# A change to a kernel

A Trainium2 kernel in Tile. Each change is traced through the code before it is run; then its result is given, and at the end why.

## The inputs

From the reference program:

~~~python
D_MODEL = 1024
BATCH = 1
SEQ = 1024
DEPTH = 1
N_META = 16
GRID_W = 64
M_HEADS = 4
M_DV = 256
M_DK = 128
M_INNER = M_HEADS * M_DV
M_CONV = 3
M_CHUNK = 64
NA_HEADS = 8
NA_DH = 64
NA_INNER = NA_HEADS * NA_DH
NA_WIN_H_MAX = 8
NA_WIN_W = 16
NA_SEG_W = NA_WIN_W
NA_REGION_W = 2 * NA_WIN_W
N_BRANCH = 2
D_FF = 4 * D_MODEL
EPS = 1e-6
NEG_LOG_GATE = -1e9
OFF_MX = 0
OFF_MO = OFF_MX + M_INNER
OFF_MG = OFF_MO + M_INNER
OFF_Q = OFF_MG + 4 * M_HEADS
OFF_K = OFF_Q + NA_INNER
OFF_V = OFF_K + NA_INNER
OFF_G = OFF_V + NA_INNER
D_IN_PROJ = OFF_G + N_BRANCH * D_MODEL
kernel_name = "hybrid_mlstm_natten_block"
_first_inputs = setup_inputs
_narrow_inputs = setup_inputs
~~~

The reference program's inputs, by name, type and shape:

~~~text
x: float32 [1, 1024, 1024]
meta_tokens: float32 [16, 1024]
norm1_g: float32 [1024]
w_in: float32 [1024, 5648]
mlstm_conv_w: float32 [3, 1, 1024]
mlstm_conv_b: float32 [1024]
mlstm_wq: float32 [4, 256, 128]
mlstm_wk: float32 [4, 256, 128]
mlstm_gate_b: float32 [4, 4]
mlstm_norm_g: float32 [4, 256]
mlstm_skip: float32 [1024]
na_q_norm_g: float32 [64]
na_k_norm_g: float32 [64]
na_rpb: float32 [8, 15, 31]
na_meta_bias: float32 [8, 16]
w_branch_a: float32 [1024, 1024]
w_branch_b: float32 [512, 1024]
w_out: float32 [1024, 1024]
norm2_g: float32 [1024]
w_ff1: float32 [1024, 4096]
w_ff2: float32 [4096, 1024]
~~~

## The kernel

This version passes the check below. Parts that the changes do not touch are left out, as marked.

~~~python
from collections import deque
from contextlib import ExitStack
import numpy as np
import concourse.bass as bass
import concourse.tile as tile
from concourse import mybir
F32 = mybir.dt.float32
F32R = mybir.dt.float32r
AF = mybir.ActivationFunctionType
OP = mybir.AluOpType
PSUM = bass.MemoryType.PSUM
DRAM = bass.MemoryType.DRAM
D = 1024
S = 1024
NM = 16
L = S + NM
KC = 8
EPS = 1e-6
BIG = 1e30
NB3 = ((0, 256), (256, 384), (640, 400))
NB2 = ((NM, 512), (NM + 512, 512))
REG0 = (0, 8, 24, 32)
NSLOT = 44
FILL = (
# ... lines 25 to 34 left out
GS, GL = 6, 8
KB, FF = 2, 9
D2 = 2
NP_ = 2
AH1, AH2, NE1, NE2, ZH, BULK = 5, 2, 1, 5, 11, 3.0
TCARGS = dict(schedule_with_timeline_sim=True)
C_G1, C_G2, C_CW, C_CB, C_NG, C_SK, C_GQ, C_GK, C_GB, NCOL = 0, 8, 16, 40, 48, 56, 64, 65, 66, 67
K_ID, K_ON, K_CM, NCON = 0, 128, 256, 288
class Filler:
    def __init__(self):
        self.jobs = deque()
        self.done = set()
        self.debt = 0.0
        self.left = 0.0
        self.weight = 0.0
    def add(self, name, gen, cost):
        self.jobs.append((name, gen))
        self.left += cost
    def plan(self, weight):
        self.weight = weight
    def _step(self):
        name, gen = self.jobs[0]
        try:
            c = next(gen)
        except StopIteration:
            self.jobs.popleft()
            self.done.add(name)
            return 0.0
        self.left -= c
        return c
    def fill(self, us):
        self.debt += us
        while self.debt > 0 and self.jobs:
            self.debt -= self._step()
        if not self.jobs:
            self.debt = 0.0
    def share(self, w):
        us = self.left * min(1.0, w / max(self.weight, 1e-9))
        self.weight -= w
        self.fill(us)
    def need(self, name):
        while name not in self.done:
            self._step()
        self.debt = min(self.debt, 0.0)
class Load:
    def __init__(self):
        self.t = {"V": 0.0, "S": 0.0, "G": 0.0, "P": 0.0}
    def add(self, kind, ns):
        if kind == "P":
            self.t["P"] += ns
        else:
            self.t[kind] = max(self.t[kind], self.t["P"]) + ns
    def pick(self, options):
        return min(options, key=lambda o: max(self.t[o[0]], self.t["P"]) + o[1])
class Eng:
    FAST = ("tensor_copy", "tensor_scalar", "memset")
    def __init__(self, eng, kind, load):
        self._e, self._k, self._l = eng, kind, load
    def __getattr__(self, name):
        fn = getattr(self._e, name)
# ... lines 95 to 112 left out
class Weights:
    def __init__(self, nc, slot, raw, ahead, hi, lo):
        self.nc, self.slot, self.raw, self.ahead = nc, slot, raw, ahead
        self.hi, self.lo = hi, lo
        self.srcs = []
        self.raws = {}
        self.parts = {}
        self.n_dma = 0
        self.n_split = 0
    def add(self, src, n):
        self.srcs.append((src, n))
        return len(self.srcs) - 1
    def load_to(self, i):
        while self.n_dma <= min(i, len(self.srcs) - 1):
            src, n = self.srcs[self.n_dma]
            t = self.raw(f"wr{self.n_dma}")
            dst = t[:, 0:n * src.shape[-1]]
            if n > 1:
                dst = dst.rearrange("p (a b) -> p a b", a=n)
            self.nc.sync.dma_start(dst, src)
            self.raws[self.n_dma] = (t, n * src.shape[-1])
            self.n_dma += 1
    def split_to(self, i):
        while self.n_split <= min(i, len(self.srcs) - 1):
            j = self.n_split
            self.load_to(j + self.ahead)
            t, w = self.raws.pop(j)
            h = self.slot(f"wh{j}", F32R)
            l = self.slot(f"wl{j}", F32R)
            self.hi(h[:, 0:w], t[:, 0:w])
            self.lo(l[:, 0:w], t[:, 0:w], h[:, 0:w], 0.5)
            self.parts[j] = (h, l)
            self.n_split += 1
    def get(self, i, ahead=1):
        self.split_to(i + ahead)
        return self.parts.pop(i)
def build(tc, A, taps=None):
    nc = tc.nc
    taps = taps or {}
    load = Load()
    V, SC, GP, PE = (Eng(e, k, load) for e, k in ((nc.vector, "V"), (nc.scalar, "S"), (nc.gpsimd, "G"), (nc.tensor, "P")))
    dma = nc.sync.dma_start
    ctx = ExitStack()
    def tap(name, ap):
        if name in taps:
            dma(taps[name], ap)
    cp = ctx.enter_context(tc.tile_pool(name="const", bufs=1))
    sp = ctx.enter_context(tc.tile_pool(name="slots", bufs=NSLOT))
    psg = ctx.enter_context(tc.tile_pool(name="psg", bufs=2, space=PSUM))
    psx = ctx.enter_context(tc.tile_pool(name="psx", bufs=6, space=PSUM))
    dp = ctx.enter_context(tc.tile_pool(name="scratch", bufs=1, space=DRAM))
    qp = ctx.enter_context(tc.tile_pool(name="tiny", bufs=8))
    def slot(name, dt=F32):
        return sp.tile([128, L], dt, name=name, tag="S")
    def bank(name="x"):
        return psx.tile([128, 512], F32, name=name, tag="x")
    def gbank(name="g"):
        return psg.tile([128, 512], F32, name=name, tag="g")
    def tiny(n=1, name="tn"):
        return qp.tile([128, 8], F32, name=name, tag="tiny")[:, 0:n]
    def free(ap):
        n = 1
        for d in ap.shape[1:]:
            n *= d
        return n
    def copy(out, src, psum=False):
        n = free(out)
        k = load.pick([("V", 65 + n * (1.1 if psum else 0.55)), ("S", 90 + n * 0.85)])[0]
        if k == "V":
            V.tensor_copy(out, src)
        else:
            SC.copy(out, src)
    def either(n, bulk):
        return V if load.pick([("V", 65 + n * 1.15), ("G", (100 + n * 2.3) * bulk)])[0] == "V" else GP
    def rest(out, src, part, bulk=1.0):
        either(free(out), bulk).tensor_sub(out, src, part.bitcast(F32))
    def mm3(out, ah, al, bh, bl, first, last):
        PE.matmul(out, ah, bh, start=first, stop=False)
        PE.matmul(out, ah, bl, start=False, stop=False)
        PE.matmul(out, al, bh, start=False, stop=last)
    cols = cp.tile([128, NCOL], F32, name="cols")
    con = cp.tile([128, NCON], F32, name="con")
# ... lines 195 to 198 left out
    def load_x(t):
        if t == 0:
            dma(xt[0][NM:128, 0:D], A["x"][0:128 - NM, :])
            dma(xt[0][0:NM, 0:D], A["meta"])
        else:
            dma(xt[t][0:rows[t], 0:D], A["x"][t * 128 - NM:t * 128 - NM + rows[t], :])
# ... lines 205 to 211 left out
    ones_r = cp.tile([128, 128], F32R, name="ones_r")
    SC.copy(ones_r, con[:, K_ON:K_ON + 128])
    eps_t = cp.tile([128, 1], F32, name="eps")
    V.memset(eps_t, EPS)
    warm = cp.tile([128, 1], F32, name="warm")
    SC.activation(warm, eps_t, AF.Sqrt)
    def col(i):
        return cols[:, i:i + 1]
    F = Filler()
    W = Weights(nc, slot, slot, 1, copy, rest)
    def wcol(src, c0, kc, width=128):
        return W.add(src[:, c0:c0 + width].rearrange("(k p) c -> p k c", p=128), kc)
    def rstd(out, ss, n, p=128):
        m = ss.shape[-1]
        v = tiny(m, "rv")[0:p]
        a = tiny(m, "ra")[0:p]
        r = tiny(m, "rr")[0:p]
        V.tensor_scalar(v, ss, 1.0 / n, EPS, OP.mult, OP.add)
        SC.activation(a, v, AF.Sqrt)
        V.reciprocal(r, a)
        V.tensor_tensor(a, r, r, OP.mult)
        V.tensor_tensor(a, a, v, OP.mult)
        V.tensor_scalar(a, a, -0.5, 1.5, OP.mult, OP.add)
        V.tensor_tensor(out, r, a, OP.mult)
    w_in = A["w_in"]
    OFF_MO, OFF_MG, OFF_Q, OFF_K, OFF_V, OFF_G = 1024, 2048, 2064, 2576, 3088, 3600
# ... lines 238 to 260 left out
    ss = cp.tile([128, 16], F32, name="ss1")
    rs = cp.tile([128, 16], F32, name="rs1")
    junk = slot("junk")
    def norm1(t):
        p = rows[t]
        x_, s_, r_ = xt[t][0:p, 0:D], ss[0:p, t:t + 1], rs[0:p, t:t + 1]
        SC.activation(junk[0:p, 0:D], x_, AF.Square, accum_out=s_)
        rstd(r_, s_, D, p)
        V.tensor_scalar(x_, x_, r_, None, OP.mult)
    def transpose_group(ts):
        o = slice(ts[0] * 128, ts[-1] * 128 + rows[ts[-1]])
        n = o.stop - o.start
        for k in range(KC):
            pt = bank("pt")
            for t in ts:
                c = t * 128 - o.start
                PE.transpose(pt[:, c:c + rows[t]], xt[t][0:rows[t], k * 128:(k + 1) * 128], ident[0:rows[t], 0:rows[t]])
            g = col(C_G1 + k)
            SC.activation(xh[k][:, o], pt[:, 0:n], AF.Identity, scale=g)
            V.scalar_tensor_tensor(xl[k][:, o], pt[:, 0:n], g, xh[k][:, o].bitcast(F32), OP.mult, OP.subtract)
# ... lines 281 to 292 left out
    for src, dst in ((0, 0), (4, 64), (8, 32), (12, 96)):
        src, dst = slice(src, src + 4), slice(dst, dst + 4)
# ... lines 295 to 297 left out
    def gemm_block(wh, wl, n0, n, ks=KC, act=(xh, xl), off=0):
        ps = gbank()[:, 0:n]
        m = slice(n0 - off, n0 - off + n)
        for k in range(ks):
            c = slice(k * 128, (k + 1) * 128)
            mm3(ps, wh[:, c], wl[:, c], act[0][k][:, m], act[1][k][:, m], k == 0, k == ks - 1)
            yield 3 * n * 0.000422
        return ps
    def gemm_in(wi, blocks, evac, ks=KC, act=(xh, xl), off=0, ahead=1):
        wh, wl = W.get(wi, ahead)
        for b, (n0, n) in enumerate(blocks):
            ps = yield from gemm_block(wh, wl, n0, n, ks, act, off)
            evac(b, n0, n, ps)
    def run(gen):
        while True:
            try:
                next(gen)
            except StopIteration as e:
                return e.value
    xm = {}
    def job_xm(j):
        xm[j] = slot(f"xm{j}")
        yield from gemm_in(w_mx[j], NB3, lambda b, n0, n, ps: copy(xm[j][:, n0:n0 + n], ps, True))
    tmo = {}
    def job_mo(j):
        tmo[j] = slot(f"tmo{j}")
        yield from gemm_in(w_mo[j], NB2, lambda b, n0, n, ps: SC.activation(
            tmo[j][:, n0 - NM:n0 - NM + n], ps, AF.Tanh, scale=0.5))
    msp = ExitStack()
    mp = msp.enter_context(tc.tile_pool(name="m", bufs=2))
    masks = mp.tile([128, 256], F32, name="masks", bufs=1)
    R = 36
# ... lines 330 to 337 left out
        ts = ((2, 3, 4), (5, 6, 7, 8), ())[b]
# ... lines 339 to 349 left out
    tm = mp.tile([128, 8, 4, 2, 4], F32, name="tm", bufs=1)
    kam = mp.tile([NM, 4], F32, name="kam", bufs=1)
    decb = mp.tile([128, 8, 8], F32, name="decb", bufs=1)
    rowd = dp.tile([8, S], F32, name="rowd")
    decd = dp.tile([8, 8], F32, name="decd")
    yad = dp.tile([8, 128, S], F32, name="yad")
    def gate_math():
# ... lines 357 to 359 left out
        ch = lambda t, p=slice(0, R): t[p, NM:L].rearrange("p (c t) -> p c t", t=128)
# ... lines 361 to 379 left out
        sc = mp.tile([R, 4, 8], F32, name="gsc", bufs=1)
# ... lines 381 to 396 left out
        dm = mp.tile([R, 1], F32, name="dm", bufs=1)
# ... lines 398 to 417 left out
    LI, WI, KA, GI = 0, 1, 2, 3
    def conv(u, e):
        j = 2 * u + e
        x_, c_ = xm[j], slot(f"xc{j}")
        SC.activation(c_, x_, AF.Identity, scale=col(C_CW + 8 + j), bias=col(C_CB + j))
        V.scalar_tensor_tensor(c_[:, 1:L], x_[:, 0:L - 1], col(C_CW + j), c_[:, 1:L], OP.mult, OP.add)
        V.scalar_tensor_tensor(c_[:, 0:L - 1], x_[:, 1:L], col(C_CW + 16 + j), c_[:, 0:L - 1], OP.mult, OP.add)
        t_ = slot(f"xt{j}")
        SC.activation(t_, c_, AF.Tanh, scale=0.5)
        V.scalar_tensor_tensor(c_, t_, 1.0, c_, OP.add, OP.mult)
        sx[j] = c_
    def conv_split(u, e):
        j = 2 * u + e
        h_, l_ = slot(f"xch{j}", F32R), slot(f"xcl{j}", F32R)
        copy(h_, sx[j])
        rest(l_, sx[j], h_)
        xcs[u, e] = h_, l_
    va = lambda t: t.rearrange("p (c e) -> p c e", c=4)
    xcs = {}
    def head_a(u, after_conv=lambda: None):
        wr = mp.tile([128, 4, 128], F32, name="wqkr", tag="wqkr", bufs=1)
# ... lines 439 to 447 left out
        wqk = mp.tile([128, 1024], F32R, name="wqk", tag="wqk", bufs=1)
# ... lines 449 to 453 left out
        vm = mp.tile([NM, 2, 260], F32R, name="vmm", tag="vmm", bufs=1)
# ... lines 455 to 495 left out
    def head_b(u, xc, wv, vh, vl, vm, qk_):
        qh, ql, kf = qk_
        kh, kl = slot(f"kh{u}", F32R), slot(f"kl{u}", F32R)
# ... lines 499 to 506 left out
        kt = mp.tile([128, 1024], F32, name="kt", tag="kt", bufs=1)
# ... lines 508 to 515 left out
        kmh = mp.tile([NM, 128], F32R, name="kmh", tag="kmh", bufs=1)
        kml = mp.tile([NM, 128], F32R, name="kml", tag="kml", bufs=1)
# ... lines 518 to 545 left out
        def kw(d, c):
            h_ = mp.tile([128, 128], F32R, name="kwh", tag=f"kwh{d}")
            l_ = mp.tile([128, 128], F32R, name="kwl", tag=f"kwl{d}")
            s = tm[:, c, KA, d, u:u + 1]
            src = kt[:, c * 128:(c + 1) * 128]
            SC.activation(h_, src, AF.Copy, scale=s)
            V.scalar_tensor_tensor(l_, src, s, h_.bitcast(F32), OP.mult, OP.subtract)
            return h_, l_
        def state(d, cprev, ps, c):
            c_ = mp.tile([128, 260], F32, name="C", tag=f"C{d}")
            if cprev is None:
                V.tensor_copy(c_[:, 0:258], ps[:, 0:258])
            else:
                V.scalar_tensor_tensor(c_[:, 0:258], cprev[:, 0:258], decb[:, d * 4 + u, c:c + 1], ps[:, 0:258],
                                       OP.mult, OP.add)
            h_ = mp.tile([128, 260], F32R, name="Ch", tag=f"Ch{d}")
            l_ = mp.tile([128, 260], F32R, name="Cl", tag=f"Cl{d}")
            copy(h_[:, 0:258], c_[:, 0:258])
            rest(l_[:, 0:258], c_[:, 0:258], h_[:, 0:258], 1.0)
            return c_, h_, l_
# ... lines 566 to 569 left out
        C = [state(0, None, pu, 0), None]
        kws = [kw(0, 0), kw(1, 7)]
        seen = [False] * 8
        ssh = mp.tile([128, 8], F32, name="ssh", tag="ssh")
        rsh = mp.tile([128, 8], F32, name="rsh", tag="rsh")
        def finish(cs):
            for c in cs:
                jk = mp.tile([128, 256], F32, name="jk", tag="jk", bufs=1)
                SC.activation(jk, hv[c // 4][:, c % 4], AF.Square, accum_out=ssh[:, c:c + 1])
            for c in (cs[0], cs[2]):
                rstd(rsh[:, c:c + 2], ssh[:, c:c + 2], 256)
            for c in cs:
                V.tensor_scalar(hv[c // 4][:, c % 4], hv[c // 4][:, c % 4], rsh[:, c:c + 1], None, OP.mult)
        def finish2(cs):
            for e in range(2):
                j = 2 * u + e
                pt = bank("pt")
                for i, c in enumerate(cs):
                    PE.transpose(pt[:, i * 128:(i + 1) * 128], hv[c // 4][:, c % 4, e * 128:(e + 1) * 128], ident)
                for i in (0, 2):
                    n0 = cs[i] * 128
                    o = ya[j][:, n0:n0 + 256]
                    V.scalar_tensor_tensor(o, pt[:, i * 128:i * 128 + 256], col(C_NG + j), o, OP.mult, OP.add)
                    V.scalar_tensor_tensor(o, tmo[j][:, n0:n0 + 256], 1.0, o, OP.add, OP.mult)
        for i in range(8):
# ... lines 595 to 619 left out
            for d in range(2):
                n_ = mp.tile([128, 258], F32, name="nn", tag=f"nn{d}")
# ... lines 622 to 664 left out
        def end():
            finish2((0, 1, 6, 7))
            for j in (2 * u, 2 * u + 1):
                dma(yad[j], ya[j])
                tap(f"ya{j}", ya.pop(j))
        return end
    rpbd = dp.tile([4, 16, 8, 480], F32, name="rpbd")
    mbias = cp.tile([128, 8, NM], F32, name="mbias")
# ... lines 673 to 685 left out
    NAT = {}
    def job_na(u):
        qf = slot(f"nqf{u}")
        yield from gemm_in(w_q[u], NB2, lambda b, n0, n, ps: copy(qf[:, n0 - NM:n0 - NM + n], ps, True),
                           ahead=1)
        kf = slot(f"nkf{u}")
        yield from gemm_in(w_k[u], NB3, lambda b, n0, n, ps: copy(kf[:, n0:n0 + n], ps, True),
                           ahead=1)
        NAT[u] = (qf, kf)
    def split_v(ps, out):
        src = ps.rearrange("p (b h c) -> p b h c", h=2, c=64)
        out = out.rearrange("p (b e c) -> p b e c", e=4, c=64)
        hi = out[:, :, 0:4:3, :]
        copy(hi, src, True)
        V.tensor_sub(out[:, :, 1:3, :], src, hi.bitcast(F32))
# ... lines 701 to 719 left out
        SC.activation(sk, sk, AF.Ln, scale=1.0 / 64, bias=eps_t)
        GP.tensor_copy(sq[:, S:L], sk[:, 0:NM])
        SC.activation(sq, sq, AF.Exp, scale=-0.5)
        SC.activation(sk, sk, AF.Exp, scale=-0.5)
        for _ in range(6):
# ... lines 725 to 728 left out
        for h_ in range(2):
# ... lines 730 to 748 left out
    LOC, MET = (NM, 0), (0, 384)
    tiles = [(u, s_, h_) for u in range(4) for s_ in range(4) for h_ in range(2)]
    vreg, smat, pts, vmeta, kreg = {}, {}, {}, {}, {}
    def s0(i):
        u, s_, h_ = tiles[i]
        qs, k2, kl, vf = NAT[u]
        if h_ == 0:
            kreg[u, s_] = NP.tile([128, 2, 544], F32R, name="kreg", tag="kreg", bufs=KB)
# ... lines 757 to 783 left out
    def s1(i):
        P = PT_[i % NP_]
# ... lines 786 to 800 left out
    def s2(i):
        u, s_, h_ = tiles[i]
        vf = NAT[u][-1]
        if i % 8 == 0:
            vt = NP.tile([128, 128], F32, name="vt")
# ... lines 806 to 810 left out
            vm = NP.tile([128, 256], F32R, name="vm", tag="vm", bufs=2)
# ... lines 812 to 814 left out
        if h_ == 0:
# ... lines 816 to 820 left out
            v_ = NP.tile([128, 1024], F32R, name="vreg", tag="vreg", bufs=2)
            split_v(pv, v_)
            vreg[u, s_] = v_
        P = PT_[i % NP_]
# ... lines 825 to 836 left out
    def two(t, c, d):
        return t[:, 0:1024].rearrange("p (b q) -> p b q", q=128)[:, c:c + d + 1:d, :]
    def s3(i):
        u, s_, h_ = tiles[i]
# ... lines 841 to 858 left out
        lo_ = NP.tile([128, 256], F32, name="plo", tag="plo", bufs=2)
# ... lines 860 to 866 left out
    GE = 16 * 0.65
    GX = 24 * 1040 * 0.000422
    gated = dp.tile([8, 128, S], F32, name="gated")
    ga = {}
    def job_gb(j):
        g_ = slot(f"gb{j}")
        yield from gemm_in(w_gb[j], NB2, lambda b, n0, n, ps: SC.activation(
            g_[:, n0 - NM:n0 - NM + n], ps, AF.Tanh, scale=0.5))
        dma(gated[j], g_[:, 0:S])
    def job_ga(j):
        def ev(b, n0, n, ps):
            if j % 2 == 0:
                ga[j // 2, b] = slot(f"ga{j}{b}")
            SC.activation(ga[j // 2, b][:, (j % 2) * 512:(j % 2) * 512 + 512], ps, AF.Tanh, scale=0.5)
        yield from gemm_in(w_ga[j], NB2, ev)
# ... lines 882 to 914 left out
    NP = nsp.enter_context(tc.tile_pool(name="nap", bufs=1))
    KR = NP.tile([128, 2, 544], F32R, name="kr")
    GP.memset(KR[64:128, 0].bitcast(F32), 0.0)
    GP.memset(KR[0:64, 1].bitcast(F32), 0.0)
    BT = [NP.tile([128, 2, 400], F32, name=f"bt{i}") for i in range(2)]
    PT_ = [NP.tile([128, 2, 528], F32, name=f"P{i}") for i in range(NP_)]
# ... lines 921 to 925 left out
    for i in range(n + D2 + 1):
# ... lines 927 to 935 left out
        if i < n:
            s1(i)
        F.share(1)
        if 0 <= i - D2 - 1 < n:
# ... lines 940 to 948 left out
    LP = ctx.enter_context(tc.tile_pool(name="late", bufs=1))
    W.raw = lambda name: LP.tile([128, 1024], F32, name=name, tag="wr", bufs=3)
    W.ahead = 2
    def late(name, dt=F32):
        return LP.tile([128, 1024], dt, name=name, tag="r", bufs=7)
    share_gp = [1.0]
    def lo(e):
        return slice(e * 512, e * 512 + 512)
    def sub(out, a, b):
        either(free(out), share_gp[0]).tensor_sub(out, a, b)
    def add(out, a, b):
        either(free(out), share_gp[0]).tensor_add(out, a, b)
    def hilo(src, name):
        h_, l_ = slot(name + "h", F32R), slot(name + "l", F32R)
        SC.copy(h_[:, 0:S], src[:, 0:S])
        rest(l_[:, 0:S], src[:, 0:S], h_[:, 0:S], share_gp[0])
        return h_, l_
    gbd = dp.tile([4, 2, 128, 1024], F32, name="gbd")
    ybs = []
    for j in range(8):
        if f"ga{j}" not in F.done:
            F.add(f"ga{j}", job_ga(j), GE)
    for u in range(4):
        F.fill(12)
        ybs.append(hilo(yb[u], f"yb{u}"))
    while F.jobs:
        F.fill(12)
    gb = {}
    def load_gb(p):
        for h_ in range(2):
            gb[p, h_] = slot(f"gbq{p}{h_}")
            dma(gb[p, h_][:, 0:1024].rearrange("p (e t) -> p e t", e=2),
                gated[2 * p:2 * p + 2, :, h_ * 512:h_ * 512 + 512].rearrange("e p t -> p e t"))
    def ev_b(j):
        def ev(b, n0, n, ps):
            o = gb[j // 2, b][:, lo(j % 2)]
            V.scalar_tensor_tensor(o, o, 1.0, ps, OP.add, OP.mult)
            if j % 2 == 1:
                dma(gbd[j // 2, b], gb.pop((j // 2, b))[:, 0:1024])
        return ev
    ASIDE = {1: "A11", 2: "A12", 3: "S4", 4: "A22", 5: "S1", 6: "S2", 7: "S3"}
    def s_parts(q, z, name):
        s1 = [slot(f"{name}s1{i}") for i in range(2)]
        for i in range(2):
            add(s1[i][:, 0:S], q[1, i][:, 0:S], q[1, 2 + i][:, 0:S])
            z["S1", i] = hilo(s1[i], f"{name}s1{i}")
        yield
        for i in range(2):
            a11, a21 = q[0, i], q[1, i]
            sub(a21[:, 0:S], a11[:, 0:S], a21[:, 0:S])
            sub(a11[:, 0:S], s1[i][:, 0:S], a11[:, 0:S])
            z["S2", i] = hilo(a11, f"{name}s2{i}")
        yield
        for i in range(2):
            z["S3", i] = hilo(q[1, i], f"{name}s3{i}")
        yield
        for i in range(2):
            z["A22", i] = hilo(q[1, 2 + i], f"{name}a22{i}")
        yield
        for i in range(2):
            sub(q[0, 2 + i][:, 0:S], q[0, 2 + i][:, 0:S], q[0, i][:, 0:S])
            z["S4", i] = hilo(q[0, 2 + i], f"{name}s4{i}")
        yield
    LATE_C = (("w10", 1), ("w10", 2), ("w11", 1))
    class Cols:
        def __init__(self, name, src, z, out, raw_slot):
            self.name, self.src, self.z, self.out, self.raw_slot = name, src, z, out, raw_slot
            self.r, self.c, self.t = {}, {}, {}
            self.gen = self.parts()
        def raw(self, e):
            if e not in self.r:
                n = f"{self.name}r{e}"
                t = slot(n) if self.raw_slot else LP.tile([128, 1024], F32, name=n, tag="wr", bufs=3)
                dma(t[:, 0:1024].rearrange("p (k c) -> p k c", k=8),
                    self.src[:, e * 128:e * 128 + 128].rearrange("(k p) c -> p k c", p=128))
                self.r[e] = t
            return self.r[e]
        def part(self, i, src):
            c = late("c", F32R) if (self.name, i) in LATE_C else slot(f"{self.name}c{i}", F32R)
            SC.copy(c[:, 0:512], src)
            rest(c[:, 512:1024], src, c[:, 0:512], share_gp[0])
            self.c[i] = c
        def parts(self):
            e = self.raw(0)
            b11, b21 = e[:, 0:512], e[:, 512:1024]
            self.part(1, b11)
            yield
            self.part(2, b21)
            yield
            o = self.raw(1)
            b12, b22 = o[:, 0:512], o[:, 512:1024]
            tt = late("tt")
            t1, t2 = tt[:, 0:512], tt[:, 512:1024]
            sub(t1, b12, b11)
            sub(t2, b22, t1)
            self.part(6, t2)
            yield
            sub(b12, b22, b12)
            self.part(7, b12)
            yield
            self.part(5, t1)
            yield
            sub(b21, b21, t2)
            self.part(4, b21)
            yield
            self.part(3, b22)
            self.r = None
            yield
        def prep(self, i, q):
            while i not in self.c:
                next(self.gen)
        def spare(self):
            if "sp" not in self.t:
                self.t["sp"] = late("sp")
            return self.t["sp"]
        def mul(self, i, q):
            ps = gbank("pf") if i in (1,2) else bank("pf")
            c = self.c.pop(i)
            for k in range(4):
                h_, l_ = self.z[ASIDE[i], k // 2]
                m = lo(k % 2)
                mm3(ps, c[:, k * 128:(k + 1) * 128], c[:, 512 + k * 128:512 + (k + 1) * 128], h_[:, m], l_[:, m],
                    k == 0, k == 3)
            t = self.t
            if i == 1:
                pu = late("pu")
                t["p1"], t["u2"] = pu[:, 0:512], pu[:, 512:1024]
                SC.copy(t["p1"], ps)
# ... lines 1077 to 1088 left out
            else:
                self.out(0, 1, ps, t["u2"])
    class Rows:
        def __init__(self, name, quarters, out):
            self.name, self.quarters, self.out = name, quarters, out
            self.q, self.z, self.w = {}, {}, {}
            self.gen = {}
        def load(self, q):
            if q not in self.q:
                self.q[q] = self.quarters(q)
        def part(self, q, i, a, b):
            self.z[q, i] = hilo(a, f"{self.name}z{q}{i}")
            self.w[q, i] = hilo(b, f"{self.name}w{q}{i}")
        def parts(self, q):
            self.load(q)
            c = slice(0, 1024)
            (a11, a12, a21, a22), (b11, b12, b21, b22) = [[t[:, c] for t in x] for x in self.q[q]]
            self.q[q] = None
            self.part(q, 1, a11, b11)
            yield
            self.part(q, 2, a12, b21)
            yield
            s1, t1 = late("s1")[:, c], late("t1")[:, c]
            add(s1, a21, a22)
            sub(t1, b12, b11)
            sub(a21, a11, a21)
            sub(a11, s1, a11)
            sub(a12, a12, a11)
            sub(b11, b22, t1)
            sub(b12, b22, b12)
            sub(b21, b21, b11)
            for i, a, b in ((6, a11, b11), (7, a21, b12), (5, s1, t1), (4, a22, b21), (3, a12, b22)):
                self.part(q, i, a, b)
                yield
        def prep(self, i, q):
            if q not in self.gen:
                self.gen[q] = self.parts(q)
            while (q, i) not in self.z:
                next(self.gen[q])
        def mul(self, i, q):
            if q == 0:
                self.ps = [bank("pf") for _ in range(4)]
            z, w = self.z.pop((q, i)), self.w.pop((q, i))
            for t in range(4):
                for a in range(2):
                    m = slice(a * 512 + t * 128, a * 512 + t * 128 + 128)
                    mm3(self.ps[t], z[0][:, m], z[1][:, m], w[0][:, lo(a)], w[1][:, lo(a)],
                        q == 0 and a == 0, q == 1 and a == 1)
            if q == 1:
                for t in range(4):
                    self.out(i, t, self.ps[t])
    seq, before, after, ready = [], {}, {}, {}
    done = 0
    def ensure(n, now):
        nonlocal done
        while done <= min(n, len(seq) - 1) and ready.get(done, 0) <= now:
            o, i, q = seq[done]
            o.prep(i, q)
            done += 1
    za = {}
    yq = {}
    def load_ya(h_):
        for i in range(4):
            yq[h_, i] = slot(f"yq{h_}{i}")
            dma(yq[h_, i][:, 0:1024].rearrange("p (e t) -> p e t", e=2),
                yad[2 * i:2 * i + 2, :, h_ * 512:h_ * 512 + 512].rearrange("e p t -> p e t"))
    def out_a(p):
        def out(h_, e, ps, addend):
            g, b = ga[p, h_][:, lo(e)], gb[p, h_][:, lo(e)]
            c = cols_a[p].spare()[:, 512:1024]
            V.tensor_add(c, ps, addend)
            V.scalar_tensor_tensor(g, g, 1.0, c, OP.add, OP.mult)
            V.scalar_tensor_tensor(g, b, 2.0, g, OP.mult, OP.add)
        return out
    cols_a = [Cols(f"wa{p}", A["w_a"][:, p * 256:p * 256 + 256], za, out_a(p), False) for p in range(4)]
    sy = s_parts(yq, za, "y")
    NBS = ((0, 512), (512, 512))
    load_gb(0)
    for j in range(8):
        if j == 7:
            cols_a[0].prep(2, 0)
        if j % 2 == 0 and j < 6:
            load_gb(j // 2 + 1)
# ... lines 1172 to 1174 left out
        if j in (3, 4):
            for i in (0, 1):
                za["A11" if j == 3 else "A12", i] = hilo(yq[0, 2 * (j - 3) + i], f"ya{j}{i}")
        if j >= 5:
            next(sy)
    ybs = None
    for _ in sy:
        pass
    zs = {}
    zf = {}
    zz = {}
    hx = []
    oa = {}
    h2d = dp.tile([S, D], F32, name="h2d")
    def norm2(t):
        zs[t] = late("jk2") if t % 4 < 2 else slot("jk2")
        SC.activation(zs[t][:, 0:D], hx[t][:, 0:D], AF.Square, accum_out=ss[:, t:t + 1])
        rstd(rs[:, t:t + 1], ss[:, t:t + 1], D)
        V.tensor_scalar(zs[t][:, 0:D], hx[t][:, 0:D], rs[:, t:t + 1], None, OP.mult)
    def zt(h_, ks):
        for k in ks:
            pt = bank("pt")
            for i in range(4):
                PE.transpose(pt[:, i * 128:(i + 1) * 128], zs[h_ * 4 + i][:, k * 128:(k + 1) * 128], ident)
            if k % 2 == 0:
                zf[h_, k // 2] = slot(f"zf{h_}{k}")
            o = zf[h_, k // 2][:, lo(k % 2)]
            if load.pick([("V", 65 + 512 * 1.1), ("S", 90 + 512 * 0.85)])[0] == "V":
                V.tensor_scalar(o, pt, col(C_G2 + k), None, OP.mult)
            else:
                SC.activation(o, pt, AF.Copy, scale=col(C_G2 + k))
    def out_quarters(q):
        a = [ga[p, h_] for p, h_ in ((q, 0), (2 + q, 0), (q, 1), (2 + q, 1))]
        b = []
        for kh in range(2):
            for ch in range(2):
                t = slot(f"wo{q}{kh}{ch}")
                r0 = kh * 512 + q * 256
                dma(t[:, 0:1024].rearrange("p (a c) -> p a c", a=2),
                    A["w_out"][r0:r0 + 256, ch * 512:ch * 512 + 512].rearrange("(a p) c -> p a c", p=128))
                b.append(t)
        return a, b
    def load_x2(t):
        x_ = slot(f"hx{t}")
        dma(x_[:, 0:D], A["x"][t * 128:(t + 1) * 128, :])
        hx.append(x_)
    def out_o(i, t, ps):
        if t == 0 and i in (1, 6):
            oa[i] = [slot(f"oa{i}{n}") for n in range(2)]
        x = lambda j: oa[j][t // 2][:, lo(t % 2)]
        h11, h12 = hx[t][:, 0:512], hx[t][:, 512:1024]
        if i in (5, 7, 4):
            h21, h22 = hx[4 + t][:, 0:512], hx[4 + t][:, 512:1024]
        def acc(o, a):
            V.scalar_tensor_tensor(o, ps, 0.25, a, OP.mult, OP.add)
        if i == 1:
            SC.activation(x(1), ps, AF.Copy, scale=0.25)
            acc(h11, h11)
        elif i == 2:
            acc(h11, h11)
        elif i == 6:
            acc(x(6), x(1))
            add(h12, h12, x(6))
        elif i == 5:
            acc(h12, h12)
            acc(h22, h22)
        elif i == 3:
            acc(h12, h12)
            finish_h(t)
        elif i == 7:
            acc(x(6), x(6))
            add(h21, h21, x(6))
            add(h22, h22, x(6))
        else:
            acc(h21, h21)
            finish_h(4 + t)
    def finish_h(t):
        dma(h2d[t * 128:(t + 1) * 128, :], hx[t][:, 0:D])
        norm2(t)
    out_p = Rows("po", out_quarters, out_o)
    z2d = dp.tile([16, 2, 128, 1024], F32, name="z2d")
    def out_1(p):
        zq, cnt = {}, [0, 0]
        def out(h_, e, ps, addend):
            if h_ not in zq:
                zq[h_] = slot(f"zq{p}{h_}")
            o = zq[h_][:, lo(e)]
            V.tensor_add(o, ps, addend)
            V.scalar_tensor_tensor(o, o, 0.0, o, OP.max, OP.mult)
            cnt[h_] += 1
            if cnt[h_] == 2:
                dma(z2d[p, h_], zq.pop(h_)[:, 0:1024])
        return out
    cols_1 = [Cols(f"w1{p}", A["w_ff1"][:, p * 256:p * 256 + 256], zz, out_1(p), p < 3) for p in range(16)]
    acc, HQ = {}, {2: (0, 0), 3: (0, 1), 4: (1, 0), 5: (1, 1)}
    NG = 4
    def quarters2(g):
        def get(q):
            a, b = [], []
            c = 2 * g + q
            for h_ in range(2):
                for kh in range(2):
                    t = slot(f"zr{c}{kh}{h_}")
                    dma(t[:, 0:1024], z2d[2 * c + kh, h_])
                    a.append(t)
            for kh in range(2):
                for ch in range(2):
                    t = slot(f"w2r{c}{kh}{ch}")
                    r0 = (4 * c + 2 * kh) * 128
                    dma(t[:, 0:1024].rearrange("p (a c) -> p a c", a=2),
                        A["w_ff2"][r0:r0 + 256, ch * 512:ch * 512 + 512].rearrange("(a p) c -> p a c", p=128))
                    b.append(t)
            return a, b
        return get
    def load_h2(name, i):
        h_, ch = HQ[i]
        ts = []
        for n in range(2):
            t = slot(f"{name}{n}")
            r0 = h_ * 512 + n * 256
            dma(t[:, 0:1024].rearrange("p (a c) -> p a c", a=2),
                h2d[r0:r0 + 256, ch * 512:ch * 512 + 512].rearrange("(a p) c -> p a c", p=128))
            ts.append(t)
        return ts
    def out_2(g):
        def out(i, t, ps):
            if g == 0 and t == 0:
                acc[i] = load_h2(f"acc{i}", i) if i in (2, 3, 4) else [slot(f"acc{i}{n}") for n in range(2)]
            if g == NG - 1 and i == 1 and t == 0:
                acc["h"] = load_h2("hq", 5)
            x = lambda j: acc[j][t // 2][:, lo(t % 2)]
            if g == 0 and i not in (2, 3, 4):
                SC.copy(x(i), ps)
            else:
                V.tensor_add(x(i), x(i), ps)
            if g < NG - 1:
                return
            if i == 2:
                add(x(2), x(2), x(1))
            elif i == 6:
                add(x(6), x(6), x(1))
            elif i == 7:
                add(x(7), x(7), x(6))
                add(x(4), x(4), x(7))
            elif i == 5:
                add(x(3), x(3), x(6))
                add(x(3), x(3), x(5))
                add(x(5), x(5), x(7))
                add(x(5), x(5), x("h"))
            if i in HQ:
                h_, ch = HQ[i]
                r0 = h_ * 512 + t * 128
                dma(A["out"][r0:r0 + 128, ch * 512:ch * 512 + 512], x(i))
        return out
    rows_2 = [Rows(f"f{g}", quarters2(g), out_2(g)) for g in range(NG)]
    def group(objs, early):
        for o in objs[:early]:
            seq.extend([(o, 1, 0), (o, 2, 0)])
        for o in objs[:early]:
            seq.extend([(o, i, 0) for i in (6, 7, 5)+(3,4)])
        for o in objs[early:]:
            seq.extend([(o, i, 0) for i in (1, 6, 2, 7, 5)+(3,4)])
    def hook(d, n, fn):
        d.setdefault(n, []).append(fn)
    group(cols_a, NE1)
    n_o = len(seq)
    seq += [(out_p, i, q) for i in (1, 2, 6, 5, 3, 7, 4) for q in range(2)]
    n_1 = len(seq)
    group(cols_1, NE2)
    n_2 = len(seq)
    seq += [(o, i, q) for o in rows_2 for i in (1, 2, 6, 7, 5, 4, 3) for q in range(2)]
    for p in range(4):
        n = next(k for k, x in enumerate(seq) if x[0] is cols_a[p])
        hook(before, max(n - 3, 0), lambda p=p: load_gba(p))
        hook(before, n, lambda p=p: (cols_a[p].raw(0), cols_a[p].raw(1)))
    def load_gba(p):
        for h_ in range(2):
            gb[p, h_] = slot(f"gba{p}{h_}")
            dma(gb[p, h_][:, 0:1024], gbd[p, h_])
    for k in range(n_o, n_o + 14):
        ready[k] = n_o - 0 if k < n_o + 3 else n_o
    for t in range(4):
        hook(before, n_o - 7 + t, lambda t=t: load_x2(t))
        hook(before, n_o + 2 + t, lambda t=t: load_x2(t + 4))
    ready[n_1] = n_o + 11
    def z_half(k0):
        zt(0, range(k0, k0 + 4))
        for i in range(2):
            zz["A11" if k0 == 0 else "A12", i] = hilo(zf[0, k0 // 2 + i], f"za{k0}{i}")
    hook(before, n_o + ZH, lambda: z_half(0))
    hook(before, n_o + ZH + 1, lambda: z_half(4))
    for p in range(NE2):
        hook(before, n_o + 9 + p, lambda p=p: cols_1[p].raw(0))
    hook(before, n_1 - 0, lambda: ensure(n_1 + 2 * NE2 - 1, n_1))
    hook(before, n_1, lambda: zt(1, range(8)))
    sz = s_parts(zf, zz, "z")
    for k in range(NE2):
        hook(before, n_1 + 2 * k + 3, lambda: next(sz))
    for p in range(16):
        n = next(k for k, x in enumerate(seq) if x[0] is cols_1[p] and x[1] == (6 if p < NE2 else 1))
        hook(before, n - 7 if p >= NE2 else max(n - 5, n_1 + 2 * NE2), lambda p=p: (cols_1[p].raw(0), cols_1[p].raw(1)))
    for g in range(1, NG):
        for q in range(2):
            hook(before, n_2 + 14 * g - 5 + 3 * q, lambda g=g, q=q: rows_2[g].load(q))
    for n, (o, i, q) in enumerate(seq):
        for fn in before.get(n, ()):
            fn()
        share_gp[0] = BULK if n >= n_1 + 2 * NE2 + 14 else 1.5 if n<n_o else 1.5 if n<n_1 else 1.0
        ah = AH2 if n >= n_2 or n_o <= n < n_1 - 6 else AH1
        if n_1 <= n < n_1 + 2 * NE2:
            ah = n_1 + 2 * NE2 - 1 - n
        ensure(n + ah, n)
        o.mul(i, q)
    ctx.close()
def layout(inp):
    f = lambda n: np.ascontiguousarray(np.asarray(inp[n]))
    out = {}
    out["x"] = f("x").reshape(S, D)
    out["meta"] = f("meta_tokens")
    out["w_in"] = f("w_in")
    out["w_a"] = f("w_branch_a")
    out["w_b"] = f("w_branch_b")
    out["w_out"] = f("w_out")
    out["w_ff1"] = f("w_ff1")
    out["w_ff2"] = f("w_ff2")
    out["wq"] = f("mlstm_wq")
    out["wk"] = f("mlstm_wk")
    out["mbias"] = f("na_meta_bias")
    cols = np.zeros((128, NCOL), np.float32)
    pk = lambda a: a.reshape(-1, 128).T
    cols[:, C_G1:C_G1 + 8] = pk(f("norm1_g"))
    cols[:, C_G2:C_G2 + 8] = pk(f("norm2_g"))
    cols[:, C_CW:C_CW + 24] = pk(f("mlstm_conv_w").reshape(3 * 1024))
    cols[:, C_CB:C_CB + 8] = pk(f("mlstm_conv_b"))
    cols[:, C_NG:C_NG + 8] = pk(f("mlstm_norm_g").reshape(1024))
    cols[:, C_SK:C_SK + 8] = pk(f("mlstm_skip"))
    cols[:, C_GQ] = np.tile(f("na_q_norm_g"), 2)
    cols[:, C_GK] = np.tile(f("na_k_norm_g"), 2)
    gb = f("mlstm_gate_b")
    for i, p in enumerate((0, 64, 32, 96)):
        cols[p:p + 4, C_GB] = gb[i]
    out["cols"] = cols
    con = np.zeros((128, NCON), np.float32)
    con[:, K_ID:K_ID + 128] = np.eye(128, dtype=np.float32)
    con[0:64, K_ON:K_ON + 64] = 1.0
    con[64:128, K_ON + 64:K_ON + 128] = 1.0
# ... lines 1421 to 1433 left out
def kernel(**inputs):
    import concourse.bacc as bacc
    from concourse.bass_utils import run_bass_kernel_spmd
    arrays = layout(inputs)
    nc = bacc.Bacc("TRN2", target_bir_lowering=False, num_devices=1, dynamic_dma_scratch_size=1024)
    aps = {n: nc.dram_tensor(n, a.shape, mybir.dt.from_np(a.dtype), kind="ExternalInput").ap()
           for n, a in arrays.items()}
    aps["out"] = nc.dram_tensor("out", (S, D), F32, kind="ExternalOutput").ap()
    with tile.TileContext(nc, **TCARGS) as tc:
        build(tc, aps)
    r = run_bass_kernel_spmd(nc, [arrays], core_ids=[0])
    return np.asarray(r.results[0]["out"]).reshape(1, S, D)
~~~

## The check

Each version is built for the chip and then run in the instruction-level simulator with its race detector on. The run must end, and the outputs must be finite and agree with the reference within bounds. A version can fail by a data race, a semaphore race, a deadlock, NaN or inf, wrong values, a read of memory that it has not written, or a refusal by the build. The simulator fills memory that was never written with NaN and refuses most reads of bytes that still belong to an earlier tile. Tile gives a tile its slot at its first write; tiles of one tag take their slots in the order in which the code first writes them, while other ready work may be reordered; a deadlock over slots is found when the kernel is built.

## Change 1, to the kernel above

~~~diff
--- before.py
+++ after.py
@@ -36,7 +36,7 @@
 KB, FF = 2, 9
 D2 = 2
 NP_ = 2
-AH1, AH2, NE1, NE2, ZH, BULK = 5, 2, 1, 5, 11, 3.0
+AH1, AH2, AH3, NE1, NE2, NT2, ZH, BULK = 5, 2, 2, 1, 5, 2, 11, 3.0
 TCARGS = dict(schedule_with_timeline_sim=True)
 C_G1, C_G2, C_CW, C_CB, C_NG, C_SK, C_GQ, C_GK, C_GB, NCOL = 0, 8, 16, 40, 48, 56, 64, 65, 66, 67
 K_ID, K_ON, K_CM, NCON = 0, 128, 256, 288
@@ -951,6 +951,8 @@
     W.ahead = 2
     def late(name, dt=F32):
         return LP.tile([128, 1024], dt, name=name, tag="r", bufs=7)
+    def raw_late(name):
+        return LP.tile([128, 1024], F32, name=name, tag="wr", bufs=3)
     share_gp = [1.0]
     def lo(e):
         return slice(e * 512, e * 512 + 512)
@@ -1019,8 +1021,7 @@
             if e not in self.r:
                 n = f"{self.name}r{e}"
                 t = slot(n) if self.raw_slot else LP.tile([128, 1024], F32, name=n, tag="wr", bufs=3)
-                dma(t[:, 0:1024].rearrange("p (k c) -> p k c", k=8),
-                    self.src[:, e * 128:e * 128 + 128].rearrange("(k p) c -> p k c", p=128))
+                dma(t[:, 0:1024], self.src[e])
                 self.r[e] = t
             return self.r[e]
         def part(self, i, src):
@@ -1089,26 +1090,35 @@
             else:
                 self.out(0, 1, ps, t["u2"])
     class Rows:
-        def __init__(self, name, quarters, out):
-            self.name, self.quarters, self.out = name, quarters, out
+        def __init__(self, name, quarters, out, tmp):
+            self.name, self.quarters, self.out, self.tmp = name, quarters, out, tmp
             self.q, self.z, self.w = {}, {}, {}
             self.gen = {}
         def load(self, q):
             if q not in self.q:
                 self.q[q] = self.quarters(q)
-        def part(self, q, i, a, b):
-            self.z[q, i] = hilo(a, f"{self.name}z{q}{i}")
-            self.w[q, i] = hilo(b, f"{self.name}w{q}{i}")
+        def part(self, q, i, a, b, da=None, db=None):
+            self.z[q, i] = self.split(a, da, f"{self.name}z{q}{i}")
+            self.w[q, i] = self.split(b, db, f"{self.name}w{q}{i}")
+        def split(self, t, src, name):
+            if src is None:
+                return hilo(t, name)
+            h_, l_ = slot(name + "h", F32R), slot(name + "l", F32R)
+            SC.copy(h_[:, 0:S], t)
+            SC.activation(l_[:, 0:S], h_[:, 0:S].bitcast(F32), AF.Copy, scale=-1.0)
+            nc.gpsimd.dma_start(l_[:, 0:S], src, accum_op=OP.add)
+            return h_, l_
         def parts(self, q):
             self.load(q)
             c = slice(0, 1024)
-            (a11, a12, a21, a22), (b11, b12, b21, b22) = [[t[:, c] for t in x] for x in self.q[q]]
+            (a11, a12, a21, a22), (b11, b12, b21, b22) = [[t[:, c] for t, _ in x] for x in self.q[q]]
+            (_, _, _, d22), (_, _, e21, e22) = [[src for _, src in x] for x in self.q[q]]
             self.q[q] = None
             self.part(q, 1, a11, b11)
             yield
-            self.part(q, 2, a12, b21)
+            self.part(q, 2, a12, b21, None, e21)
             yield
-            s1, t1 = late("s1")[:, c], late("t1")[:, c]
+            s1, t1 = self.tmp("s1")[:, c], self.tmp("t1")[:, c]
             add(s1, a21, a22)
             sub(t1, b12, b11)
             sub(a21, a11, a21)
@@ -1117,8 +1127,10 @@
             sub(b11, b22, t1)
             sub(b12, b22, b12)
             sub(b21, b21, b11)
-            for i, a, b in ((6, a11, b11), (7, a21, b12), (5, s1, t1), (4, a22, b21), (3, a12, b22)):
-                self.part(q, i, a, b)
+            n = None
+            for i, a, b, da, db in ((6, a11, b11, n, n), (7, a21, b12, n, n), (5, s1, t1, n, n), (4, a22, b21, d22, n),
+                                    (3, a12, b22, n, e22)):
+                self.part(q, i, a, b, da, db)
                 yield
         def prep(self, i, q):
             if q not in self.gen:
@@ -1160,7 +1172,7 @@
             V.scalar_tensor_tensor(g, g, 1.0, c, OP.add, OP.mult)
             V.scalar_tensor_tensor(g, b, 2.0, g, OP.mult, OP.add)
         return out
-    cols_a = [Cols(f"wa{p}", A["w_a"][:, p * 256:p * 256 + 256], za, out_a(p), False) for p in range(4)]
+    cols_a = [Cols(f"wa{p}", A["w_a"][2 * p:2 * p + 2], za, out_a(p), False) for p in range(4)]
     sy = s_parts(yq, za, "y")
     NBS = ((0, 512), (512, 512))
     load_gb(0)
@@ -1204,15 +1216,13 @@
             else:
                 SC.activation(o, pt, AF.Copy, scale=col(C_G2 + k))
     def out_quarters(q):
-        a = [ga[p, h_] for p, h_ in ((q, 0), (2 + q, 0), (q, 1), (2 + q, 1))]
+        a = [(ga[p, h_], None) for p, h_ in ((q, 0), (2 + q, 0), (q, 1), (2 + q, 1))]
         b = []
         for kh in range(2):
             for ch in range(2):
                 t = slot(f"wo{q}{kh}{ch}")
-                r0 = kh * 512 + q * 256
-                dma(t[:, 0:1024].rearrange("p (a c) -> p a c", a=2),
-                    A["w_out"][r0:r0 + 256, ch * 512:ch * 512 + 512].rearrange("(a p) c -> p a c", p=128))
-                b.append(t)
+                dma(t[:, 0:1024], A["w_out"][kh * 2 + q, ch])
+                b.append((t, None))
         return a, b
     def load_x2(t):
         x_ = slot(f"hx{t}")
@@ -1251,7 +1261,7 @@
     def finish_h(t):
         dma(h2d[t * 128:(t + 1) * 128, :], hx[t][:, 0:D])
         norm2(t)
-    out_p = Rows("po", out_quarters, out_o)
+    out_p = Rows("po", out_quarters, out_o, late)
     z2d = dp.tile([16, 2, 128, 1024], F32, name="z2d")
     def out_1(p):
         zq, cnt = {}, [0, 0]
@@ -1265,7 +1275,7 @@
             if cnt[h_] == 2:
                 dma(z2d[p, h_], zq.pop(h_)[:, 0:1024])
         return out
-    cols_1 = [Cols(f"w1{p}", A["w_ff1"][:, p * 256:p * 256 + 256], zz, out_1(p), p < 3) for p in range(16)]
+    cols_1 = [Cols(f"w1{p}", A["w_ff1"][2 * p:2 * p + 2], zz, out_1(p), p < 3) for p in range(16)]
     acc, HQ = {}, {2: (0, 0), 3: (0, 1), 4: (1, 0), 5: (1, 1)}
     NG = 4
     def quarters2(g):
@@ -1275,33 +1285,33 @@
             for h_ in range(2):
                 for kh in range(2):
                     t = slot(f"zr{c}{kh}{h_}")
-                    dma(t[:, 0:1024], z2d[2 * c + kh, h_])
-                    a.append(t)
+                    src = z2d[2 * c + kh, h_]
+                    dma(t[:, 0:1024], src)
+                    a.append((t, src))
             for kh in range(2):
                 for ch in range(2):
                     t = slot(f"w2r{c}{kh}{ch}")
-                    r0 = (4 * c + 2 * kh) * 128
-                    dma(t[:, 0:1024].rearrange("p (a c) -> p a c", a=2),
-                        A["w_ff2"][r0:r0 + 256, ch * 512:ch * 512 + 512].rearrange("(a p) c -> p a c", p=128))
-                    b.append(t)
+                    src = A["w_ff2"][2 * c + kh, ch]
+                    dma(t[:, 0:1024], src)
+                    b.append((t, src))
             return a, b
         return get
-    def load_h2(name, i):
+    def load_h2(ts, i):
         h_, ch = HQ[i]
-        ts = []
-        for n in range(2):
-            t = slot(f"{name}{n}")
+        for n, t in enumerate(ts):
             r0 = h_ * 512 + n * 256
             dma(t[:, 0:1024].rearrange("p (a c) -> p a c", a=2),
                 h2d[r0:r0 + 256, ch * 512:ch * 512 + 512].rearrange("(a p) c -> p a c", p=128))
-            ts.append(t)
         return ts
     def out_2(g):
         def out(i, t, ps):
             if g == 0 and t == 0:
-                acc[i] = load_h2(f"acc{i}", i) if i in (2, 3, 4) else [slot(f"acc{i}{n}") for n in range(2)]
+                new = {2: (slot, slot), 3: (slot, slot), 4: (raw_late, raw_late), 5: (late, raw_late)}.get(i, (late, late))
+                acc[i] = [fn(f"acc{i}{n}") for n, fn in enumerate(new)]
+                if i in (2, 3, 4):
+                    load_h2(acc[i], i)
             if g == NG - 1 and i == 1 and t == 0:
-                acc["h"] = load_h2("hq", 5)
+                acc["h"] = load_h2([slot(f"hq{n}") for n in range(2)], 5)
             x = lambda j: acc[j][t // 2][:, lo(t % 2)]
             if g == 0 and i not in (2, 3, 4):
                 SC.copy(x(i), ps)
@@ -1326,7 +1336,7 @@
                 r0 = h_ * 512 + t * 128
                 dma(A["out"][r0:r0 + 128, ch * 512:ch * 512 + 512], x(i))
         return out
-    rows_2 = [Rows(f"f{g}", quarters2(g), out_2(g)) for g in range(NG)]
+    rows_2 = [Rows(f"f{g}", quarters2(g), out_2(g), slot) for g in range(NG)]
     def group(objs, early):
         for o in objs[:early]:
             seq.extend([(o, 1, 0), (o, 2, 0)])
@@ -1340,7 +1350,8 @@
     n_o = len(seq)
     seq += [(out_p, i, q) for i in (1, 2, 6, 5, 3, 7, 4) for q in range(2)]
     n_1 = len(seq)
-    group(cols_1, NE2)
+    group(cols_1[:-NT2], NE2)
+    seq += [(o, i, 0) for i in (1, 6, 2, 7, 5, 3, 4) for o in cols_1[-NT2:]]
     n_2 = len(seq)
     seq += [(o, i, q) for o in rows_2 for i in (1, 2, 6, 7, 5, 4, 3) for q in range(2)]
     for p in range(4):
@@ -1375,12 +1386,14 @@
         hook(before, n - 7 if p >= NE2 else max(n - 5, n_1 + 2 * NE2), lambda p=p: (cols_1[p].raw(0), cols_1[p].raw(1)))
     for g in range(1, NG):
         for q in range(2):
-            hook(before, n_2 + 14 * g - 5 + 3 * q, lambda g=g, q=q: rows_2[g].load(q))
+            hook(before, n_2 + 14 * g - 7 + 3 * q, lambda g=g, q=q: rows_2[g].load(q))
+    for q in range(2):
+        hook(before, n_2 - 4 + 3 * q, lambda q=q: rows_2[0].load(q))
     for n, (o, i, q) in enumerate(seq):
         for fn in before.get(n, ()):
             fn()
-        share_gp[0] = BULK if n >= n_1 + 2 * NE2 + 14 else 1.5 if n<n_o else 1.5 if n<n_1 else 1.0
-        ah = AH2 if n >= n_2 or n_o <= n < n_1 - 6 else AH1
+        share_gp[0] = 1e6 if n >= n_2 - 8 else BULK if n >= n_1 + 2 * NE2 + 14 else 1.5 if n < n_1 else 1.0
+        ah = AH3 if n >= n_2 else AH2 if n_o <= n < n_1 - 6 else AH1
         if n_1 <= n < n_1 + 2 * NE2:
             ah = n_1 + 2 * NE2 - 1 - n
         ensure(n + ah, n)
@@ -1392,11 +1405,15 @@
     out["x"] = f("x").reshape(S, D)
     out["meta"] = f("meta_tokens")
     out["w_in"] = f("w_in")
-    out["w_a"] = f("w_branch_a")
+    blk = lambda w, n: np.ascontiguousarray(
+        w.reshape(w.shape[0] // 128, 128, -1, n).transpose(2, 1, 0, 3)).reshape(-1, 128, w.shape[0] // 128 * n)
+    qtr = lambda w: np.ascontiguousarray(
+        w.reshape(-1, 2, 128, 2, 512).transpose(0, 3, 2, 1, 4)).reshape(-1, 2, 128, 1024)
+    out["w_a"] = blk(f("w_branch_a"), 128)
     out["w_b"] = f("w_branch_b")
-    out["w_out"] = f("w_out")
-    out["w_ff1"] = f("w_ff1")
-    out["w_ff2"] = f("w_ff2")
+    out["w_out"] = qtr(f("w_out"))
+    out["w_ff1"] = blk(f("w_ff1"), 128)
+    out["w_ff2"] = qtr(f("w_ff2"))
     out["wq"] = f("mlstm_wq")
     out["wk"] = f("mlstm_wk")
     out["mbias"] = f("na_meta_bias")
~~~

### Trace

1. Hunks in order.
- Constants: adds AH3=2, NT2=2.
- `raw_late`: F32 tile of pool `late`, tag "wr", bufs=3.
- `Cols.raw`: one flat DMA from `self.src[e]`.
- `Rows`: new `tmp` allocator. New `split` writes F32R slots `h_`, `l_` by two ScalarE ops, then a GpSimd DMA with `accum_op=OP.add` into `l_`. Quarters become (tile, source) pairs; sources go to parts 2, 4, 3.
- `cols_a`, `cols_1`: index `w_a`, `w_ff1` by block.
- `out_quarters`: `w_out[kh*2+q, ch]`, sources None. `out_p` uses `late` as `tmp`.
- `quarters2`: `w_ff2[2c+kh, ch]`; returns DRAM sources. `rows_2` uses `slot` as `tmp`.
- `load_h2`, `out_2`: accumulators move between tags "S", "r", "wr".
- `seq`: the last two `cols_1` are interleaved.
- Hooks: loads earlier, new loads for g=0; `share_gp` and `ah` changed.
- `layout`: `blk`, `qtr`.

2. Layouts. `blk` on w[1024, N]: reshape to [k, p, b, n], transpose to [b, p, k, n], so block b holds w[k*128+p, b*128+n] at column k*128+n. That matches the old "(k p) c -> p k c". `src[e]` is block 2p+e, columns p*256+e*128, as before.
`qtr`: [R, a, p, ch, c] to [R, ch, p, a, c], row R*256+a*128+p. For `w_out` the old r0 = kh*512+q*256 gives R = 2kh+q. For `w_ff2` the old r0 = (4c+2kh)*128 gives R = 2c+kh; c=7, kh=1 gives 15 of 16. All indices agree.

3. Values in `split`. `l_` = -h, then + src, so `l_` = src - h. This needs t equal to src at the call. `b21` in part 2 is split before `sub(b21, b21, b11)`. `a22` and `b22` are only read by the add/sub block. `d22` is the fourth entry of `a`, `e21` and `e22` the third and fourth of `b`. Part 4 passes None for the modified `b21`, part 3 None for the modified `a12`. The algebra holds.

4. Legality of the accumulating DMA. The Trainium skill's page "DMA: Bandwidth & Descriptors" states that accumulate and cast are GpSimd-only, and that a float32r destination always casts. The DMA is on `nc.gpsimd`, F32 source, F32R destination, so it casts and accumulates together. Whether both may combine, the Trainium skill does not say. The scratch is `dynamic_dma_scratch_size=1024`; a [128, 1024] transfer has 128 rows of 4 KiB. The page "Debugging Trainium Hangs" names too many Pool-queue descriptors for the carveout as a hang cause. Whether 1024 suffices cannot be settled from the code. This stays an open risk, for refusal or hang. Ordering: the activation writes `l_`, the DMA updates it, `mm3` reads it, all on one tile that Tile tracks; no other DMA touches those bytes.

5. Does the early load of `z2d` follow its writers? The tail of `seq` is 14 entries, A=cols_1[14], B=cols_1[15]:
n_2-14 A1, -13 B1, -12 A6, -11 B6, -10 A2, -9 B2, -8 A7, -7 B7, -6 A5, -5 B5, -4 A3, -3 B3, -2 A4, -1 B4.
`rows_2[0].load(0)` at n_2-4 has c=0 and reads `z2d[0..1]`; `load(1)` at n_2-1 reads `z2d[2..3]`. Those were stored by cols_1[0..3], far earlier. With AH1=5, `ensure` reaches index n_2 at n_2-5 and loads q=0 one step before the hook; same data. For g=3, q=1: hook at n_2+38, c=7, `z2d[14..15]`, stored by n_2-1. Every read comes after its store in code order.

6. Raw hooks for p=14, 15. First entries with x[1]==1 are n_2-14 and n_2-13, so hooks fire at n_2-21 and n_2-20. cols_1[13] occupies n_2-21 to n_2-15, hook at n_2-28. Tag "wr" has 3 slots, and A, B have `raw_slot` False.
Write order on "wr": 13r0, 13r1, 14r0, 14r1, 15r0, 15r1. Interleaving needs the four tiles 14r0, 14r1, 15r0, 15r1. Can 15r1 get a slot?

7. Lifetimes in `Cols.parts`. Order: 1, 2, then 6, 7, 5, 4, 3. r0 holds b11, b21; its last read is `self.part(4, b21)`. r1 holds b12, b22; its last read is `self.part(3, b22)`. `prep(6)` runs parts 2 and 6; `prep(3)` runs parts 4 and 3.
14r0, 14r1 and 15r0 fill the three slots once 13r0 and 13r1 are released. 15r1 waits until 14r0 is released, that is A's part 4.
A's part 4 needs `sub(b21, b21, t2)`, with t2 from A's `tt`, and a tag "S" slot for `w114c4`.

8. What stands before that slot write? Tiles of one tag are first written in code order. Prep order: A1, B1, A2+A6, B2+B6, A7, B7, A5, B5, A4+A3, B4+B3. So on tag "S" the tile `w115c6` precedes `w114c4`. `LATE_C` covers only w10 and w11, so both are `slot` tiles.
The first write of `w115c6` is `SC.copy(c[:, 0:512], src)` with src = t2 of B. t2 comes from `sub(t2, b22, t1)`, and t1 from `sub(t1, b12, b11)`; `b12`, `b22` are views of 15r1.

9. The chain, closed by hand.
- DMA into 15r1 needs a free "wr" slot.
- The holders are 14r0, 14r1, 15r0. 14r0 is freed after A's part 4; 14r1 after A's part 3, later still; 15r0 after B's part 4, which needs t2 of B and so 15r1.
- A's part 4 begins with the first write of `w114c4`, tag "S".
- That write follows the first write of `w115c6`, earlier in code on the same tag.
- `w115c6` needs t2 of B, which needs 15r1.
Is there an escape through a different assignment? Tag order on "wr" fixes 14r0, 14r1, 15r0 ahead of 15r1, and none can release first. In the passing code the columns ran one after another, so part 4 of column p preceded part 6 of column p+1 on tag "S", and three slots sufficed: r0, r1, next r0, then next r1 after part 4. The interleave inverts that order. For NE2=5 the early group interleaves only parts 1 and 2, which read r0 alone; three of those five use `slot`. The cycle is independent of timing.

10. Remaining places. Tag "r", 7 slots, in `out_2`: acc 1, 6, 7 take two each, acc 5 one: 7. `s1`, `t1` of `rows_2` moved to `slot`, so no eighth tile is printed; part of `Cols.mul` is left out, and its `pu`, `sp` tiles end with the columns. Tag "wr": acc 4 takes two, acc 5 one: 3. First writes are unchanged: `SC.copy(x(i), ps)` or `load_h2`. Tag "S" loses ten accumulator tiles and gains `s1`, `t1` and earlier quarter loads; a full count against 44 cannot be formed. PSUM use is unchanged. `share_gp` of 1e6 only steers work to VectorE.

11. Weighing. The slot cycle of step 9 is certain from the printed lines and is found at scheduling. The cast-plus-accumulate DMA of step 4 could be refused earlier, during tracing, but no printed line establishes that. Layouts, values and DRAM ordering check out. The forecast is a deadlock over the "wr" slots, found when the kernel is built, with a refusal of the new DMA as the second candidate.

Verdict before the run: it deadlocks (chance of passing: 7 in 100).

### Result

The version deadlocked.

~~~text
DeadlockException: Deadlock detected!
Tile w115r1_12846 (needed by I-12847, InstDMACopy from kernel.py::1024) is waiting for a slot of tag 'wr' of pool 'late' (bufs=3); all of that tag's slots are held by w114r0_12818, w114r1_12820, w115r0_12844.
Tile pf_13038 (needed by I-13039, InstMatmult from kernel.py::111) is waiting for a slot of tag 'g' of pool 'psg' (bufs=2); all of that tag's slots are held by pf_12966, pf_12985.
If the tiles on a line above must be live at the same time, raise bufs= for their tag or give some of them another tag.
  line 1459, in kernel: with tile.TileContext(nc, **TCARGS) as tc:
~~~

## Trying a fix

Steps 6 to 9 found this fault: `w115r1` waits for tag 'wr' (bufs=3), held by `w114r0`, `w114r1` and `w115r0`. The 'g' line for `pf_13038` likely follows from it. The interleaved pair needs a fourth raw place; one tag "S" slot for `w115r0` supplies it.

~~~diff
--- before.py
+++ after.py
@@ -1021,5 +1021,5 @@
             if e not in self.r:
                 n = f"{self.name}r{e}"
-                t = slot(n) if self.raw_slot else LP.tile([128, 1024], F32, name=n, tag="wr", bufs=3)
+                t = slot(n) if self.raw_slot > e else LP.tile([128, 1024], F32, name=n, tag="wr", bufs=3)
                 dma(t[:, 0:1024], self.src[e])
                 self.r[e] = t
@@ -1276,5 +1276,5 @@
                 dma(z2d[p, h_], zq.pop(h_)[:, 0:1024])
         return out
-    cols_1 = [Cols(f"w1{p}", A["w_ff1"][2 * p:2 * p + 2], zz, out_1(p), p < 3) for p in range(16)]
+    cols_1 = [Cols(f"w1{p}", A["w_ff1"][2 * p:2 * p + 2], zz, out_1(p), 2 * (p < 3) + (p == 15)) for p in range(16)]
     acc, HQ = {}, {2: (0, 0), 3: (0, 1), 4: (1, 0), 5: (1, 1)}
     NG = 4
~~~

The pair then keeps three raws on "wr", and `w115r1` takes a place that column 13 gives up. Tag "S" rises by one while 28 z tiles, up to 8 parts and 2 outputs live: about 39 of 44. The later peak near `n_2 - 1` counts close to 44, but `w115r0` is gone by then. That tight count and the untested cast-and-accumulate DMA remain the risks; a pass is likelier than not. Chance of passing: 73 in 100.

The patched version passed the check.

The run confirms that one more raw place, on tag "S", cures the fault for the check; the patched version was not run on a chip. The interleave stays, and the patch gives up one tag "S" slot until column 15's part 4. The forecast's slot counts were reckoned partly on left-out lines of `Cols.mul`; the pass shows that tag "S" does not deadlock, not that its peak is 44.

## Why change 1 failed

The deciding rule is the check's: tiles of one tag are first written in code order. The interleave therefore lets column 15's part 6 stand ahead of column 14's part 4, whose raw tile it needs released. Before the change, part 4 of one column preceded part 6 of the next, so three raw slots sufficed.

On a chip. The build stops while the instructions are being ordered, so no program exists and nothing reaches a chip.

The trace in hindsight. Step 9 decided it, on steps 6 to 8.

Step 5 is false in "`load(1)` at n_2-1 reads `z2d[2..3]`". With AH1=5, `ensure` reaches n_2+1 at n_2-4 and loads there; the hook then does nothing. The stores still come first.

Step 10 did not foresee the wait on tag "g". Its "PSUM use is unchanged" holds for the number of banks but not for their order: the interleave puts column 15's `i == 1` bank between column 14's two on that tag. Column 15's `late("tt")` stands ahead of both `late("pu")` tiles on tag "r", so the `SC.copy(t["p1"], ps)` that drains each `i == 1` bank waits too.

Step 4's doubt: the patched version keeps the accumulating GpSimd DMA into F32R, so the build accepts it and the simulator completes it.

To carry over. When a change interleaves the steps of two objects that draw on one small pool tag, count the tiles live together against `bufs`. Then check whether the step that frees a slot must, by tag order, follow a write that needs the waiting tile.
